# A change to a kernel

A Trainium2 kernel in raw Bass. Each change is traced through the code before it is run; then its result is given, and at the end why.

## The inputs

From the reference program:

~~~python
D_MODEL = 2048
BATCH = 1
SEQ = 256
DEPTH = 1
ATTN_WIDTH = D_MODEL // 2
HEAD_DIM_ATTN = 128
N_HEADS_ATTN = ATTN_WIDTH // HEAD_DIM_ATTN
DILATION_PATTERNS = ((128, 1), (512, 4), (2048, 16))
RET_WIDTH = D_MODEL // 2
N_HEADS_RET = 4
RET_V_DIM = RET_WIDTH // N_HEADS_RET
RET_QK_DIM = RET_V_DIM // 2
RET_CHUNK = 128
MIX_WIDTH = ATTN_WIDTH + RET_WIDTH
IN_SPLIT_SIZES = (ATTN_WIDTH, ATTN_WIDTH, ATTN_WIDTH, ATTN_WIDTH,
                  N_HEADS_RET * RET_QK_DIM, N_HEADS_RET * RET_QK_DIM, RET_WIDTH, RET_WIDTH)
IN_PROJ_WIDTH = sum(IN_SPLIT_SIZES)
IN_SPLIT_IDX = tuple(int(i) for i in np.cumsum(IN_SPLIT_SIZES)[:-1])
NORM_EPS = 1e-6
MASK_VALUE = -1e30
DEPTH_2 = 2
N_A = DEPTH_2 // 2
N_B = DEPTH_2 - N_A
A_QK_DIM = 128
A_V_DIM = 2 * A_QK_DIM
A_HEADS = D_MODEL // A_V_DIM
A_WIDTH = A_HEADS * A_V_DIM
B_HEAD_DIM = 128
B_HEADS = D_MODEL // B_HEAD_DIM
B_WIDTH = B_HEADS * B_HEAD_DIM
BLOCK = 128
NEG = -1e30
EPS = 1e-5
_drawn_inputs = setup_inputs
def setup_inputs(seed=0):
    out = dict(first_inputs(seed))
    for name, value in second_inputs(seed + 1).items():
        if name != "x":
            out[name + "_2"] = value
    return out
def setup_inputs(seed=0):
    import zlib
    import numpy as np
    out = dict(_drawn_inputs(seed))
    spreads = {}
    factors = {'norm_gain': 8.0,
     'b_ada': 3.62,
     'final_gain': 2.694,
     'b_mod_2': 5.839,
     'a_lam_k2_2': 8.0,
     'a_subln_g_2': 8.0,
     'kv_b_mod_2': 8.0}
    for name, (base, spread) in spreads.items():
        noise = np.random.default_rng([zlib.crc32(name.encode()), seed]).standard_normal(out[name].shape)
        drawn = base * np.exp(spread * noise) if base else spread * noise
        out[name] = __import__('jax').numpy.asarray(drawn.astype(out[name].dtype))
    for name, factor in factors.items():
        out[name] = (out[name] * factor).astype(out[name].dtype)
    return out
~~~

## The kernel

This version passes the check below. Parts that the changes do not touch are left out, as marked.

~~~python
import math
from contextlib import ExitStack
import numpy as np
import concourse.bass as bass
from concourse import mybir
F32 = mybir.dt.float32
F32R = mybir.dt.float32r
ALU = mybir.AluOpType
ACT = mybir.ActivationFunctionType
P = 128
D = 2048
SEQ = 256
TT = SEQ // P
KT = D // P
CHUNK = 512
STEP_KT = 2
STEPS = KT // STEP_KT
# ... lines 18 to 20 left out
TURN_BANKS = 4
TURNS = KT // 2
# ... lines 23 to 38 left out
MODS = 11
# ... lines 40 to 42 left out
PAIR_STEPS = 2 * STEPS
STEP_HALVES = (2, 5, 8, 11, 14, 17, 20, 23, 25, 27, 29, 31, 33, 35, 37)
STEP_AT = [{h: s for s, h in enumerate(STEP_HALVES)}] + 2 * [{2 * s: s for s in range(1, 19)}]
# ... lines 46 to 51 left out
TILE_ROUNDS = ((0, 0), (0, 1), (0, 2), (1, 0), (1, 1), (1, 2), (0, 3), (1, 3))
BY_ACT = (1, 2, 4, 5, 7)
BY_HALVES = (0, 3, 6)
TURN_PAIR = (0, 7, 9, 17, 19, 23, 27)
FORGET_PAIR = 21
FORGET_COPY, FORGET_TURN, FORGET_SIGMOID = 4, 6, 11
FORGET_SUMS = 2
TURN_BEGINS = {6: 1, 16: 3, 22: 5, 26: 6}
# ... lines 60 to 65 stand in the diff
DECAY_BEGIN, DECAY_EXP, DECAY_MIDDLE, DECAY_LN, DECAY_END = (4, 13), (4, 14), (4, 15), (5, 0), (5, 1)
DECAY_TABLE_AT = {(5, 3): 0, (5, 4): 1, (5, 5): 2, (5, 6): 3}
SPLIT_FORGET_AT = (17, 10)
FIRST_PAIR = 3
# ... lines 70 to 109 left out
VEC_GAIN, VEC_BIAS = 0, KT
VEC_FINAL = VEC_BIAS + MODS * KT
VEC_LN_G, VEC_LN_B = VEC_FINAL + KT, VEC_FINAL + 2 * KT
VECS = VEC_FINAL + 3 * KT
# ... lines 114 to 203 left out
def two_blocks(nc, a, out):
    UNITS = [DIL_HEADS + RET_HEADS, 2 * DIFF_HEADS, FOX_HEADS]
# ... lines 206 to 220 left out
    T = t_uses(UNITS, has_probs)
    ROOTS = [("x",)]
    for layer in range(3):
# ... lines 224 to 227 left out
    with ExitStack() as ctx:
# ... lines 229 to 232 left out
        def sem(name):
            return ctx.enter_context(nc.semaphore(name))
        resid = sb("resid", [P, TT, D])
        act_parts = sb("act_parts", [P, KT, 2, SEQ], F32R)
        act_hi, act_lo = act_parts[:, :, 0], act_parts[:, :, 1]
# ... lines 238 to 242 left out
        Q, K, V = 0, 1, 2
        heads = area[:].rearrange("p w t (u n) -> p w (t u) n", n=SEQ)
# ... lines 245 to 250 left out
        vecs = sb("vecs", [P, VECS])
        products = sb("products", [P, MODS, KT])
        mod = sb("mod", [P, MODS, KT])
        scales = sb("scales", [P, 4, KT])
        kv_shift = sb("kv_shift", [P, KT])
        qk_t = sb("qk_t", [P, 2, 4 * P])
        probs = sb("probs", [P, 4 * 384])
        probs_t = sb("probs_t", [P, 2, 4 * P])
# ... lines 259 to 284 left out
        side = sb("side", [P, 2, CHUNK])
# ... lines 286 to 301 left out
        rows_landed = sem("rows_landed")
# ... lines 303 to 306 left out
        half_used = sem("half_used")
# ... lines 308 to 325 left out
        t_free = sem("t_free")
        turned = sem("turned")
        turned_hi = sem("turned_hi")
        turned_lo = sem("turned_lo")
# ... lines 330 to 347 left out
        scales_ready = sem("scales_ready")
# ... lines 349 to 360 left out
        resid_ready = sem("resid_ready")
# ... lines 362 to 364 left out
        x_squared = sem("x_squared")
        x_meaned = sem("x_meaned")
        meaned = sem("meaned")
        def spare(n):
# ... lines 369 to 374 stand in the diff
        def wait(eng, s, value):
            if isinstance(value, int) and value <= 0:
                return
            eng.wait_ge(s, value)
# ... lines 379 to 381 left out
        x_half = [slice(n * D // 2, (n + 1) * D // 2) for n in range(2)]
        half_sums = (most_squares, square_sums)
        c_row, ones = area[0:1, V, 0], side[0:1, 0, 0:P]
        def decay_table(h):
            return area[:, K, h // 2, 1024 + (h % 2) * 512:1024 + (h % 2) * 512 + 512]
        def decay_other(h):
            return decay_table(h + 1) if h + 1 < RET_HEADS else side[:, 1]
# ... lines 389 to 409 left out
        def row_of(v):
            return v.rearrange("(a n) -> a n", a=1).broadcast_to([P, v.shape[0]])
        def row_slot(g):
            return g % GEMV_RING
        def gemv_slot(g):
            i = row_slot(g)
            row = gw[:, i].rearrange("p (t n) -> p t n", t=TT)
            if g < 2:
                return row, gw_landed[i], 16
            if g < HEAD_TILES:
                return row, front_landed[i], 16 * (g // GEMV_RING + (i == 2))
            return row, gw_landed[i], 16 * (g // GEMV_RING + 1 - HEAD_TILES // GEMV_RING)
        def mod_at(g):
            return (g % 2, g // 2) if g < HEAD_TILES else (g // KT, g % KT)
        ret_qk = area[:, Q, :, 1024:2048].rearrange("p t (h c e) -> p t c h e", c=2, e=HEAD)
# ... lines 425 to 429 left out
        def part_scale(q):
            return QK_SCALE if q in (0, 1, 7) else 1.0
        def turn_bank(m, r):
# ... lines 433 to 438 stand in the diff
        def unit_bank(unit):
            return acc_banks[unit % 4]
        def root_at(layer, s):
            u = s - 3
            return u if 0 <= u < UNITS[layer] and is_normed(layer, u) else None
        def steps_of(pair, half):
            for layer in range(3):
                at = half + PAIR_STEPS * (pair - ATTENTION_PAIR[layer])
# ... lines 447 to 450 left out
        MOD_SRC = ([(a["t_ada"], D * i) for i in range(3)] + [(a["t_mod0"], D * i) for i in range(3)]
                   + [(a["t_kv_mod"], D * i) for i in range(2)] + [(a["t_mod1"], D * i) for i in range(3)])
        DECAY_LOADS, DECAY_LOADS_AT, BIAS_LOADS_AT = 4, 60, 56
        gate_rows = nc.dram_tensor("gate_rows", (3, D), F32, kind="Internal").ap()
        next_silus = nc.dram_tensor("next_silus", (D,), F32, kind="Internal").ap()
# ... lines 456 to 458 left out
        def _(sp):
            sp.dma_start(c_row, a["c"]).then_inc(c_landed[0], 16)
            for n, landed in enumerate((x_begun[1], x_landed[1])):
                sp.dma_start(resid[:, 1, x_half[n]], a["x"][0, P:2 * P, x_half[n]]).then_inc(landed, 16)
            sp.dma_start(vecs[:], a["t_vecs"]).then_inc(vecs_landed, 16)
# ... lines 464 to 471 left out
            def load_row(g):
# ... lines 473 to 475 left out
                src, row = MOD_SRC[b]
                sp.dma_start(dst, src[row + k * P:row + (k + 1) * P].rearrange("p (t n) -> p t n", t=TT)
                             ).then_inc(landed, 16)
            for k in range(FRONT_STEPS):
# ... lines 480 to 483 left out
                wait(sp, half_used, k - SLOTS + 1)
# ... lines 485 to 495 left out
            with sp.Fori(0, WEIGHT_CHUNKS) as i:
                for j in range(STEPS):
                    k = FRONT_STEPS + j
                    sp.wait_ge(half_used, i * STEPS + (k - SLOTS + 1))
                    load_step(i * (STEPS * P) + k * P, j)
            for n in range(2 * TT):
                tt, cols = n // 2, slice(n % 2 * D // 2, (n % 2 + 1) * D // 2)
                sp.wait_ge(resid_ready, 2 * TT + n + 1)
                sp.dma_start(out[0, tt * P:(tt + 1) * P, cols], resid[:, tt, cols]).then_inc(stored, 16)
            sp.wait_ge(stored, 16 * 2 * TT)
        @block.gpsimd
        def _(pool):
            pool.memset(minus_half[:], -0.5).then_inc(consts_ready, 1)
            def load(g):
# ... lines 510 to 512 left out
                if g == 3 * KT + GEMV_RING - 1:
                    pool.wait_ge(gemv_used, 3 * KT)
                    pool.wait_ge(c_stored, 16)
                    pool.dma_start(c_act[:], row_of(next_silus)).then_inc(c_landed[1], 16)
                b, k = mod_at(g)
                src, row = MOD_SRC[b]
# ... lines 519 to 595 left out
        def _(pe):
# ... lines 597 to 649 left out
            def turn_round(m, src, r):
                wait(pe, turned_lo, TURNS * (m - 1) + (r - TURN_BANKS + 1 if r >= TURN_BANKS else 0))
                bank = turn_bank(m, r)
                for k in range(2):
                    for tt in range(TT):
                        kt = 2 * r + k
                        last = nc.tensor.transpose(bank[:, k * SEQ + tt * P:k * SEQ + (tt + 1) * P],
                                                   src[:, tt, kt * P:(kt + 1) * P], ident[:])
                last.then_inc(turned, 1)
            def half(p, h):
# ... lines 660 to 667 left out
                pe.wait_ge(lo_ready, PAIR_STEPS * p + h + 1)
                products(c, j)
            def unit_half(p, h):
# ... lines 671 to 675 left out
                pe.wait_ge(lo_ready, PAIR_STEPS * p + h + 1)
# ... lines 677 to 688 left out
                last.then_inc(half_used, 1)
            def products(c, j):
# ... lines 691 to 693 left out
                last.then_inc(half_used, 1)
# ... lines 695 to 703 left out
            def tiled_pair(p):
                for h in range(PAIR_STEPS - COVER):
                    half(p, h)
                for tt in range(TT):
                    for j in range(STEPS - COVER, STEPS):
                        if tt == TT - 1 and j == STEPS - 2:
                            first_rounds(NORM_PAIR.index(p))
                        if tt == 0:
                            pe.wait_ge(lo_ready, PAIR_STEPS * p + STEPS + j + 1)
# ... lines 713 to 715 left out
                        if tt == TT - 1:
                            last.then_inc(half_used, 1)
                    if tt == 0:
                        last.then_inc(tile_done, 1)
            def last_pair(p):
# ... lines 721 to 723 left out
                for tt in range(TT):
                    for j in range(STEPS):
                        if tt == 0:
                            pe.wait_ge(lo_ready, PAIR_STEPS * p + STEPS + j + 1)
                        for k in range(STEP_KT):
                            last = tile_products(1, j, k, tt, early_hi[:, j] if j < LEAD else None)
                        if tt == TT - 1:
                            last.then_inc(half_used, 1)
                    if tt == 0:
                        last.then_inc(tile_done, 1)
            def first_rounds(layer):
                pe.wait_ge(t_free, T["end", layer])
                pe.wait_ge(normed, 2 * TT * layer + 1)
                m = TURN_PAIR.index(NORM_PAIR[layer] + 1)
                tile_round(m, 0)
                tile_round(m, 1)
# ... lines 740 to 745 stand in the diff
                                               resid[:, tt, kt * P:(kt + 1) * P], ident[:])
                last.then_inc(turned, 1)
            def normed_pair(m, layer):
                p = TURN_PAIR[m]
                done = TURNS * (m - 1)
                def tile_step(j, tt):
                    if tt == 0:
                        pe.wait_ge(lo_ready, PAIR_STEPS * p + j + 1)
# ... lines 754 to 756 left out
                def tile_ready(j, tt):
                    i = TILE_ROUNDS.index((tt, j // 2))
# ... lines 759 to 762 left out
                    else:
                        pe.wait_ge(turned_hi, done + i + 1)
                        pe.wait_ge(turned_lo, done + i + 1)
# ... lines 766 to 777 left out
                for j in range(COVER):
                    tile_ready(j, 1)
                    tile_step(j, 1).then_inc(half_used, 1)
# ... lines 781 to 786 left out
                for h in range(COVER, PAIR_STEPS):
                    if h < STEPS:
                        pe.wait_ge(turned_hi, done + TURNS)
                        pe.wait_ge(turned_lo, done + TURNS)
# ... lines 791 to 803 stand in the diff
                        pe.wait_ge(finished, OUT0[layer] + OUTS[layer])
                    pe.wait_ge(gated, 8 * layer + TT * (2 * r * P // CHUNK + 1))
                    turn_round(m, area[:, y_place(layer)], r)
            def begun_pair(p):
                m = TURN_PAIR.index(p)
                for h in range(PAIR_STEPS):
                    if p in UNIT_PAIRS and h in (0, 2):
                        pe.wait_ge(turned_hi, TURNS * (m - 1) + (h + 2) * TURNS // 4)
                        pe.wait_ge(turned_lo, TURNS * (m - 1) + (h + 2) * TURNS // 4)
                    elif p not in UNIT_PAIRS and h < STEPS:
                        pe.wait_ge(turned_hi, TURNS * (m - 1) + h + 1)
                        pe.wait_ge(turned_lo, TURNS * (m - 1) + h + 1)
                    half(p, h)
                    turn_rounds(p, h)
            def plain_pair(p):
                for h in range(PAIR_STEPS):
# ... lines 820 to 835 left out
            def scores_step(layer, s):
                units, u0 = UNITS[layer], UNIT0[layer]
                if layer == 0 and s < units:
                    u = s
                    pe.wait_ge(evacuated, 10 if u < 4 else 12 if u < DIL_HEADS else 20)
                    wait(pe, t_free, T[("qk", layer, u)])
# ... lines 842 to 848 left out
                if 0 <= s - 1 < units:
                    u = s - 1
                    if layer == 0:
                        pe.wait_ge(t_free, T[("qk", layer, u)] + 1)
# ... lines 853 to 867 left out
            def values_step(layer, s):
                units, u0, o0 = UNITS[layer], UNIT0[layer], OUT0[layer]
                if has_probs(layer, s - 2):
                    u = s - 2
                    pe.wait_ge(t_free, T[("probs", layer, u)])
# ... lines 873 to 961 left out
        def _(act):
            for n, landed in enumerate((x_begun[0], x_landed[0])):
                act.dma_start(resid[:, 0, x_half[n]], a["x"][0, 0:P, x_half[n]]).then_inc(landed, 16)
            act.dma_start(ident[:], a["t_ident"]).then_inc(ident_landed, 16)
            act.dma_start(next_c, a["c_2"].rearrange("a (k p) -> (a k) p", p=P)).then_inc(c_begun, 16)
            def split_high(half, j, landed):
                b = j % LEAD
                act.wait_ge(raw_landed[j % SLOTS], landed)
                wait(act, half_used, half + (1 - LEAD))
                nc.scalar.copy(w_hi[:, b], raw[:, j % SLOTS]).then_inc(hi_ready, 1)
# ... lines 972 to 975 left out
            def decay_powers(n):
# ... lines 977 to 981 left out
                nc.scalar.activation(decay_other(n), side[:, 1], ACT.Exp,
                                     scale=decay[:, 4 + n:5 + n]).then_inc(decay_exped, 1)
            def keep(dst_of, scale):
                def copy_out(i, p0, c):
                    for tt in range(TT):
                        nc.scalar.activation(dst_of(i, p0, c, tt), acc_banks[2 * c + tt][:], ACT.Copy,
                                             scale=scale).then_inc(evacuated, 1)
                return copy_out
            def silu_gate(layer):
                def copy_out(i, p0, c):
                    if p0 == GATE_PAIR[0]:
                        act.wait_ge(decay_used, RET_HEADS)
                    for tt in range(TT):
                        wait(act, gated, i * 4 + (8 * layer + 4 * (p0 - GATE_PAIR[layer]) + 2 * c + tt - 1))
                        nc.scalar.activation(side[:, tt], acc_banks[2 * c + tt][:], ACT.Silu).then_inc(evacuated, 1)
                return copy_out
            def split_early(p, h):
                act.wait_ge(raw_landed[h], 16 * (2 * p + 1))
                nc.scalar.copy(early_hi[:, h], raw[:, h]).then_inc(hi_ready, 1)
            def split_late(p, n):
                act.wait_ge(raw_landed[COVER + n], 16 * (2 * p + 2))
                nc.scalar.copy(late_hi[:, n], raw[:, COVER + n]).then_inc(hi_ready, 1)
# ... lines 1004 to 1009 left out
            def tile_round(m, n, i, shift):
# ... lines 1011 to 1020 left out
                act.wait_ge(turned, TURNS * (m - 1) + i + 1)
                act_at = BY_ACT.index(i)
                if act_at >= 3:
                    act.wait_ge(turned_lo, TURNS * (m - 1) + BY_ACT[act_at - 3] + 1)
                full = spare(act_at)
                for k in range(4):
                    kt = 4 * q + k
                    last = nc.scalar.activation(full[:, k * P:(k + 1) * P], turn_bank(m, i)[:, k * P:(k + 1) * P],
                                                ACT.Identity, scale=scales[:, n, kt:kt + 1],
                                                bias=shift[:, kt:kt + 1])
                last.then_inc(tile_shifted_act, 1)
                act.wait_ge(tile_shifted_act, len(BY_ACT) * layer + act_at + 1)
                nc.scalar.copy(act_hi[:, 4 * q:4 * q + 4, tt * P:(tt + 1) * P],
                               full.rearrange("p (k t) -> p k t", k=4)).then_inc(turned_hi, 1)
            def turn_tiles(m, n, shift):
                act.wait_ge(scales_ready, n)
                def split(j):
                    k = PAIR_STEPS * TURN_PAIR[m] + j
                    act.wait_ge(raw_landed[j], 16 * (k // SLOTS + 1))
                    act.wait_ge(half_used, k + 1 - 2 * LEAD)
                    nc.scalar.copy(w_hi[:, j % LEAD], raw[:, j]).then_inc(hi_ready, 1)
                split_early(TURN_PAIR[m], 2)
                tile_round(m, n, 0, shift)
                split_early(TURN_PAIR[m], 3)
                tile_round(m, n, 1, shift)
# ... lines 1046 to 1051 stand in the diff
                tile_round(m, n, 5, shift)
# ... lines 1053 to 1058 stand in the diff
                for j in range(STEPS):
                    act.wait_ge(raw_landed[j], 16 * (2 * p + 2))
                    if j >= LEAD:
                        act.wait_ge(half_used, PAIR_STEPS * p + j + 1)
                    nc.scalar.copy(early_hi[:, j] if j < LEAD else w_hi[:, j % LEAD], raw[:, j]).then_inc(hi_ready, 1)
            def pair(i, p0, copy_out):
                for h in range(PAIR_STEPS):
# ... lines 1066 to 1070 left out
                    if p0 in NORM_PAIR and h >= PAIR_STEPS - LEAD:
                        if h + LEAD - PAIR_STEPS < EARLY_IN_PAIR:
                            split_early(p0 + 1, h + LEAD - PAIR_STEPS)
                    elif p0 in NORM_PAIR and h >= PAIR_STEPS - COVER:
                        split_late(p0, h + COVER - PAIR_STEPS)
                    elif static and p0 - 1 in NORM_PAIR and h < LEAD:
                        pass
                    else:
                        chunk_halves(i, 2, 2 * p0 + (h + LEAD) // STEPS, [(h + LEAD) % STEPS])
# ... lines 1080 to 1085 stand in the diff
                        sigmoid_ln(0, 2 * RET_HEADS)
                    if (p0, h) in DECAY_TABLE_AT:
                        decay_powers(DECAY_TABLE_AT[p0, h])
                    if (p0, h) == LAMBDA_AT:
# ... lines 1090 to 1094 left out
                    if static and (p0, h) == (FORGET_PAIR + 1, FORGET_SUMS):
                        act.wait_ge(t_ready, T[("sums",)] + 1)
                        nc.scalar.copy(forget_rows, t_bank[0:FOX_HEADS, 0:SEQ]).then_inc(t_free, 1)
                        act.wait_ge(t_free, T[("sums",)] + 1)
# ... lines 1099 to 1105 left out
                    elif copy_out and j == STEPS - 1:
                        act.wait_ge(half_used, i * 16 + (16 * p0 + h + 1))
                        copy_out(i, p0, c)
            def keep_unit_low(p, h):
                unit, _ = unit_of(p, h)
                act.wait_ge(half_used, PAIR_STEPS * p + h + 1)
                wait(act, unit_kept, unit - 3)
                nc.scalar.activation(unit_low[:, unit % 4], unit_bank(unit)[:, SEQ:2 * SEQ], ACT.Copy,
# ... lines 1114 to 1134 stand in the diff
                act.wait_ge(weighed, OUT0[layer] + OUTS[layer])
                act.wait_ge(gate_stored, 16 * (layer + 1))
                act.dma_start(area[:, K, 0], row_of(gate_rows[layer])).then_inc(gate_landed, 16)
            def norm_rows(layer):
                gain, shift = row_places(layer)
# ... lines 1140 to 1147 stand in the diff
                    u = s
                    act.wait_ge(t_ready, T[("qk", layer, u)] + 1)
                    wait(act, scored, u0 + u - 1 if u >= 2 else u0)
                    nc.scalar.copy(qk_t[:, u % 2], t_bank[:]).then_inc(t_free, 1)
            def exp_step(layer, s):
                units, u0, o0 = UNITS[layer], UNIT0[layer], OUT0[layer]
                if 0 <= s - 1 < units and not is_ret(layer, s - 1):
# ... lines 1155 to 1159 left out
                    elif u >= 4:
                        act.wait_ge(finished, o0 + u - 3)
                    for tt, (c0, c1) in enumerate(blocks(layer)):
                        nc.scalar.activation(p[:, c0:c1], p[:, c0:c1], ACT.Exp, scale=-1.0,
# ... lines 1164 to 1172 left out
            def values_step(layer, s):
                if has_probs(layer, s - 2):
# ... lines 1175 to 1177 left out
                    act.wait_ge(t_ready, T[("probs", layer, u)] + 1)
                    wait(act, weighed, o0 + h - 1 if h >= 2 else o0)
                    nc.scalar.copy(probs_t[:, h % 2, 0:w], t_bank[:, 0:w]).then_inc(t_free, 1)
# ... lines 1181 to 1195 left out
            def load_row(u):
                act.wait_ge(forget_stored, 32)
                act.dma_start(forget_bias(u), row_of(forget_sums[u])).then_inc(row_landed[u % 2], 16)
# ... lines 1199 to 1204 left out
            def lambda_loads():
                act.wait_ge(turned_lo, TURNS * 2)
                for n, name in enumerate(("a_lam_q1_2", "a_lam_q2_2", "a_lam_k1_2", "a_lam_k2_2")):
                    act.dma_start(probs[:, n * HEAD:(n + 1) * HEAD], row_of(a[name][0])).then_inc(lambda_landed, 16)
                act.dma_start(subln[:], row_of(a["a_subln_g_2"][0])).then_inc(lambda_landed, 16)
            def forget_loads():
                act.wait_ge(weighed, OUT0[1] + OUTS[1])
                act.dma_start(w_forget.rearrange("p k n -> p (k n)"), a["t_forget"]).then_inc(forget_landed, 16)
                act.dma_start(b_forget[:], row_of(a["kv_b_f_2"])).then_inc(forget_landed, 16)
# ... lines 1214 to 1235 left out
            def head_kt(kt):
# ... lines 1237 to 1239 left out
                scale, shift = scales[:, 0, kt:kt + 1], mod[:, ADA_SHIFT, kt:kt + 1]
                def high():
                    nc.scalar.activation(act_hi[:, kt].rearrange("p (t n) -> p t n", t=TT), src, ACT.Identity,
                                         scale=scale, bias=shift).then_inc(head_hi, 1)
# ... lines 1244 to 1248 left out
                nc.scalar.activation(side[:, kt % 2, 0:SEQ].rearrange("p (t n) -> p t n", t=TT), src, ACT.Identity,
                                     scale=scale, bias=shift).then_inc(head_shifted, 1)
# ... lines 1251 to 1266 left out
            def keep_part(n):
                for q in closed_at(n, 0):
                    act.wait_ge(half_used, n + 1)
                    for tt in range(TT):
                        nc.scalar.activation(part(q, tt), banks[2 * bank_of(q, 0) + tt][:], ACT.Copy,
                                             scale=part_scale(q)).then_inc(parted, 1)
# ... lines 1273 to 1333 left out
        def _(dve):
# ... lines 1335 to 1357 left out
            def gemv_step(g):
# ... lines 1359 to 1365 left out
                nc.vector.tensor_tensor_reduce(out=w, in0=w, in1=c_act[:].rearrange("p (t n) -> p t n", t=TT),
                                               scale=1.0, scalar=0.0, op0=ALU.mult,
# ... lines 1368 to 1446 left out
            def finish_mod(b):
                dve.wait_ge(gemv_used, KT * (b + 1))
                nc.vector.tensor_tensor(mod[:, b], products[:, b], vecs[:, VEC_BIAS + KT * b:VEC_BIAS + KT * (b + 1)],
                                        ALU.add).then_inc(mod_ready, 1)
            def gate_y(layer):
                heads = ((4, 8, 10, 12), (2, 4, 6, 8), (4, 8, 12, 16))[layer]
                def take(i, p0, c):
                    p1 = p0 - GATE_PAIR[layer]
                    dve.wait_ge(finished, OUT0[layer] + heads[2 * p1 + c])
                    for tt in range(TT):
                        y = area[:, y_place(layer), tt, bass.ds(i * (2 * CHUNK) + (2 * p1 + c) * CHUNK, CHUNK)]
                        dve.wait_ge(evacuated, evac_at(p0) + 2 * c + tt + 1)
                        nc.vector.tensor_tensor(y, y, side[:, tt], ALU.mult).then_inc(gated, 1)
# ... lines 1460 to 1468 left out
            def gate_chunk(layer, p0, c):
                dve.wait_ge(half_used, PAIR_STEPS * p0 + STEPS * (c + 1))
# ... lines 1471 to 1474 left out
            def sum_chunk(layer, p0, c):
                n = 2 * (p0 - OUT_PAIR[layer]) + c
                cols = chunk_cols(layer, p0, c)
                for tt in range(TT):
                    x = resid[:, tt, cols]
                    dve.wait_ge(evacuated, evac_at(p0) + 2 * c + tt + 1)
                    nc.vector.scalar_tensor_tensor(out=x, in0=x, scalar=DN_ALPHA if layer else 1.0, in1=side[:, tt],
                                                   op0=ALU.mult, op1=ALU.add).then_inc(summed, 1)
                if layer == 0:
                    return
                for tt in range(TT):
                    dve.wait_ge(summed, 8 * layer + 2 * n + tt + 1)
                    nc.vector.bn_stats(stats[:, tt, n], resid[:, tt, cols]).then_inc(measured, 1)
            def last_pair(p0):
# ... lines 1489 to 1491 left out
                def low(j):
                    dve.wait_ge(hi_ready, PAIR_STEPS * p0 + STEPS + j + 1)
# ... lines 1494 to 1499 left out
                dve.wait_ge(half_used, PAIR_STEPS * p0 + STEPS)
# ... lines 1501 to 1511 left out
                for tt in range(TT):
                    dve.wait_ge(summed, 8 * 2 + 4 + tt + 1)
                    nc.vector.bn_stats(stats[:, tt, 2], resid[:, tt, first_col]).then_inc(measured, 1)
                low(LEAD + 3)
                gain, shift = row_places(2)
                half_row = [slice(n * D // 2, (n + 1) * D // 2) for n in range(2)]
                cols = slice(D - CHUNK, D)
                for tt in range(TT):
                    if tt == 0:
                        dve.wait_ge(tile_done, 3)
                    else:
                        dve.wait_ge(half_used, PAIR_STEPS * PAIRS)
                    nc.vector.tensor_tensor(side[:, tt], acc_banks[2 * c + tt][:], area[:, K, 0, cols], ALU.mult
                                            ).then_inc(evacuated, 1)
                    dve.wait_ge(evacuated, evac_at(p0) + 2 * c + tt + 1)
                    nc.vector.scalar_tensor_tensor(out=resid[:, tt, cols], in0=resid[:, tt, cols], scalar=DN_ALPHA,
                                                   in1=side[:, tt], op0=ALU.mult, op1=ALU.add).then_inc(summed, 1)
                    dve.wait_ge(summed, 8 * 2 + 6 + tt + 1)
                    nc.vector.bn_stats(stats[:, tt, 3], resid[:, tt, cols]).then_inc(measured, 1)
                    dve.wait_ge(measured, TT + 8 + 6 + tt + 1)
# ... lines 1532 to 1538 stand in the diff
                                                       op0=ALU.subtract, op1=ALU.mult).then_inc(normed, 1)
                    dve.wait_ge(root_ready, ROOTS["norm", 2, tt] + 1)
                    for n, x in enumerate(half_row):
                        dve.wait_ge(normed, 4 * TT + 2 * tt + n + 1)
                        nc.vector.scalar_tensor_tensor(out=resid[:, tt, x], in0=resid[:, tt, x],
                                                       scalar=rstd[:, tt:tt + 1], in1=shift[:, x],
                                                       op0=ALU.mult, op1=ALU.add).then_inc(resid_ready, 1)
            def pair(p, take=None):
                gemv = gemv_steps(p)
                for h in range(PAIR_STEPS):
                    if (p, h) == (22, STEPS):
                        scale_turn(3, mod[:, B_SHIFT], B_SCALE)
# ... lines 1551 to 1577 left out
                    if (p, h) == (FORGET_PAIR, FORGET_COPY):
                        dve.wait_ge(t_ready, T[("forget_rows",)] + 1)
                        for n, used in enumerate((forget_copied, t_free)):
                            cols = slice(n * P, (n + 1) * P)
                            nc.vector.tensor_copy(side[0:FOX_HEADS, 0, cols], t_bank[0:FOX_HEADS, cols]
# ... lines 1583 to 1594 left out
            def keep_unit(unit):
                which, u, scale = unit_place(unit)
                dve.wait_ge(unit_low_kept, unit + 1)
                nc.vector.scalar_tensor_tensor(out=heads[:, which, u], in0=unit_bank(unit)[:, 0:SEQ], scalar=scale,
# ... lines 1599 to 1626 stand in the diff
                nc.vector.tensor_tensor(act_lo[:, 2 * r:2 * r + 2], side[:, r % 2].rearrange("p (k t) -> p k t", k=2),
# ... lines 1628 to 1635 stand in the diff
                dve.wait_ge(turned_hi, TURNS * (m - 1) + r + 1)
                nc.vector.tensor_tensor(act_lo[:, 2 * r:2 * r + 2],
                                        banks[4 + r % TURN_BANKS][:].rearrange("p (k t) -> p k t", k=2),
                                        act_hi[:, 2 * r:2 * r + 2].bitcast(F32), ALU.subtract).then_inc(turned_lo, 1)
            def square_most():
                dve.wait_ge(chunk_squared, 3 * TT)
                link(nc.vector.tensor_tensor(most_squares[:], chunk_squares[:, :, 0], chunk_squares[:, :, 1], ALU.add))
                link(nc.vector.tensor_tensor(most_squares[:], most_squares[:], chunk_squares[:, :, 2], ALU.add))
                link(nc.vector.tensor_scalar(most_squares[:], most_squares[:], 1.0 / D, NORM_EPS, ALU.mult, ALU.add))
            def norm_pair_end(layer, m, n, shift, scale):
                p0 = NORM_PAIR[layer]
                cols = slice(D - CHUNK, D)
                x = resid[:, :, cols]
                steps = PAIR_STEPS * (p0 + 1)
                turn_shift = kv_shift if layer else shift
                def gate_tile(tt):
                    if tt == 0:
                        dve.wait_ge(tile_done, layer + 1)
                    else:
                        dve.wait_ge(half_used, steps)
                    nc.vector.tensor_tensor(side[:, tt], acc_banks[2 + tt][:], area[:, K, 0, cols], ALU.mult
                                            ).then_inc(evacuated, 1)
                def sum_tile(tt):
                    dve.wait_ge(evacuated, evac_at(p0) + 2 + tt + 1)
                    nc.vector.scalar_tensor_tensor(out=x[:, tt], in0=x[:, tt], scalar=DN_ALPHA if layer else 1.0,
                                                   in1=side[:, tt], op0=ALU.mult, op1=ALU.add).then_inc(summed, 1)
# ... lines 1662 to 1670 left out
                def spread_tile(tt):
                    if layer == 0:
                        dve.wait_ge(measured, tt + 1)
                        nc.vector.scalar_tensor_tensor(out=mean_sq[:, tt:tt + 1], in0=chunk_squares[:, tt, 3:4],
                                                       scalar=1.0 / D, in1=most_squares[:, tt:tt + 1], op0=ALU.mult,
                                                       op1=ALU.add).then_inc(var_ready, 1)
# ... lines 1677 to 1689 left out
                def shift_halves(i):
                    tt, q = TILE_ROUNDS[i]
                    dve.wait_ge(turned, TURNS * (m - 1) + i + 1)
# ... lines 1693 to 1700 left out
                def low_halves(i):
# ... lines 1702 to 1707 left out
                    dve.wait_ge(turned_hi, TURNS * (m - 1) + i + 1)
                    second = (slice(None), slice(4 * q + 2, 4 * q + 4), slice(tt * P, (tt + 1) * P))
                    nc.vector.tensor_tensor(act_lo[second], full[:, 2:4], act_hi[second].bitcast(F32), ALU.subtract
                                            ).then_inc(turned_lo, 1)
                def low_round(i):
                    tt, q = TILE_ROUNDS[i]
                    dve.wait_ge(turned_hi, TURNS * (m - 1) + i + 1)
                    tile = (slice(None), slice(4 * q, 4 * q + 4), slice(tt * P, (tt + 1) * P))
                    nc.vector.tensor_tensor(act_lo[tile], spare(BY_ACT.index(i)).rearrange("p (k t) -> p k t", k=4),
                                            act_hi[tile].bitcast(F32), ALU.subtract).then_inc(turned_lo, 1)
# ... lines 1718 to 1749 left out
                shift_halves(3)
# ... lines 1751 to 1753 left out
                shift_halves(6)
                low_round(5)
                low_halves(6)
                chunk_halves(0, 2, chunk, (6,))
                low_round(7)
                chunk_halves(0, 2, chunk, (7,))
# ... lines 1760 to 1772 stand in the diff
                    layer, u = step[0], step[1] - 3
                    if 0 <= u < UNITS[layer] and is_normed(layer, u):
                        finish_normed(layer, u)
            def finish_normed(layer, u):
# ... lines 1777 to 1815 left out
            def scores_step(layer, s):
                units, u0 = UNITS[layer], UNIT0[layer]
                if 0 <= s - 1 < units:
# ... lines 1819 to 1821 left out
                    if layer == 0 and u >= 3:
                        if is_ret(layer, u - 3):
                            dve.wait_ge(weighed, OUT0[layer] + u - 2)
                        else:
                            dve.wait_ge(t_ready, T[("probs", layer, u - 3)] + 1)
                    if layer == 1 and u >= 4:
                        dve.wait_ge(t_ready, T[("probs", layer, (u - 4) | 1)] + 1)
                    if layer == 2 and u >= 4:
                        dve.wait_ge(t_ready, T[("probs", layer, u - 4)] + 1)
                    if is_ret(layer, u):
                        nc.vector.tensor_tensor(p, s_bank[:], decay_table(u - DIL_HEADS), ALU.mult).then_inc(maxed, 2)
                    else:
# ... lines 1834 to 1846 left out
                        for tt, (c0, c1) in enumerate(blocks(layer)):
                            nc.vector.tensor_tensor_reduce(
                                out=p[:, c0:c1], in0=s_bank[:, c0:c1], in1=b[:, c0:c1], scale=-1.0, scalar=FLT_MAX,
                                op0=ALU.add, op1=ALU.min, accum_out=neg_max[:, u % 4, tt:tt + 1]).then_inc(maxed, 1)
# ... lines 1851 to 1856 left out
            def sigmoid_middle(n, cols):
                _, _, e, w, _, d, one = sigmoid_rows(cols)
                dve.wait_ge(sigmoid_to_dve, 2 * n + 1)
                nc.vector.tensor_scalar(w, e, 1.0, None, ALU.add).then_inc(sigmoid_to_act, 1)
# ... lines 1861 to 1938 left out
        for i, (q, kt) in enumerate(units):
# ... lines 1940 to 1977 left out
~~~

## The check

Each version is built for the chip and then run in the instruction-level simulator with its race detector on. The run must end, and the outputs must be finite and agree with the reference within bounds. A version can fail by a data race, a semaphore race, a deadlock, NaN or inf, wrong values, a read of memory that it has not written, or a refusal by the build. The simulator fills memory that was never written with NaN and refuses most reads of bytes that still belong to an earlier tile.

## Change 1, to the kernel above

~~~diff
--- before.py
+++ after.py
@@ -60,6 +60,8 @@
 TURN_ENDS = {7: 1, 17: 3, 27: 6}
 GATED_ROUNDS = 6
 TURN_END_AT = 2
+TURN_KEPT, KEPT_FROM = 5, 4
+SHIFT_ROW_AT = (19, 8)
 NORM_ROW_AT = {(10, 3): (0, 0), (10, 10): (0, 1), (20, 3): (1, 0), (20, 10): (1, 1)}
 SQUARES_AT = {(7, 11): 0, (8, 3): 1, (8, 12): 2}
 LAMBDA_AT = (13, 6)
@@ -369,6 +371,7 @@
             return probs[:, n % 3 * CHUNK:(n % 3 + 1) * CHUNK]
         chunk_squared = sem("chunk_squared")
         tile_shifted = sem("tile_shifted")
+        x_kept = sem("x_kept")
         first_hi = sem("first_hi")
         first_lo = sem("first_lo")
         tile_shifted_act = sem("tile_shifted_act")
@@ -433,6 +436,10 @@
             return banks[4 + r % TURN_BANKS]
         def row_places(layer):
             return area[:, K, 1], area[:, Q, 1]
+        shift_halves = (probs_t[:].rearrange("p a n -> p (a n)"), probs[:, 0:D // 2])
+        x_turned = heads[:, Q]
+        def turned_before(m):
+            return TURNS * (m - 1 - (m > TURN_KEPT))
         def y_place(layer):
             return V if layer else Q
         unit_low = qk_t[:].rearrange("p a (b n) -> p (a b) n", n=SEQ)
@@ -740,6 +747,8 @@
             def tile_round(m, i):
                 tt, q = TILE_ROUNDS[i]
                 wait(pe, turned_lo, TURNS * (m - 1) + (i - TURN_BANKS + 1 if i >= TURN_BANKS else 0))
+                if m == KEPT_FROM and i >= TURN_BANKS:
+                    pe.wait_ge(x_kept, i - TURN_BANKS + 1)
                 for k in range(4):
                     kt = 4 * q + k
                     last = nc.tensor.transpose(turn_bank(m, i)[:, k * P:(k + 1) * P],
@@ -791,13 +800,9 @@
                     half(p, h)
             def turn_rounds(p, h):
                 for m, r in rounds_at(p, h):
-                    layer = {1: 0, 3: 1, 6: 2}.get(m)
-                    if layer is None:
-                        if r == 0:
-                            pe.wait_ge(t_free, T[("sums",)] + 1)
-                            pe.wait_ge(resid_ready, 2 * TT)
-                        turn_round(m, resid, r)
+                    if m == TURN_KEPT:
                         continue
+                    layer = {1: 0, 3: 1, 6: 2}[m]
                     if r == 0:
                         pe.wait_ge(t_free, T["end", layer])
                         pe.wait_ge(maxed, 2 * (UNIT0[layer] + UNITS[layer]))
@@ -1046,6 +1051,8 @@
                 split(4)
                 tile_round(m, n, 2, shift)
                 split(5)
+                if m == KEPT_FROM:
+                    keep_rounds(m, range(TURN_BANKS))
                 tile_round(m, n, 3, shift)
                 tile_round(m, n, 4, shift)
                 split(6)
@@ -1053,6 +1060,16 @@
                 tile_round(m, n, 6, shift)
                 tile_round(m, n, 7, shift)
                 split(7)
+                if m == KEPT_FROM:
+                    keep_rounds(m, range(TURN_BANKS, TURNS))
+            def keep_rounds(m, rounds):
+                for i in rounds:
+                    tt, q = TILE_ROUNDS[i]
+                    if i == 0:
+                        act.wait_ge(half_used, PAIR_STEPS * TURN_PAIR[m])
+                    act.wait_ge(turned, turned_before(m) + i + 1)
+                    nc.scalar.copy(x_turned[:, 4 * q:4 * q + 4, tt * P:(tt + 1) * P],
+                                   turn_bank(m, i)[:].rearrange("p (k t) -> p k t", k=4)).then_inc(x_kept, 1)
             def last_pair(p):
                 for h in range(STEPS - LEAD):
                     chunk_halves(0, 2, 2 * p, [h + LEAD])
@@ -1080,6 +1097,10 @@
                     if step:
                         exp_step(*step)
                         values_step(*step)
+                    if (p0, h) == SHIFT_ROW_AT:
+                        late_shift_row()
+                    if (p0, h) == (22, 0):
+                        act.wait_ge(resid_ready, 2 * TT)
                     if static and (p0, h) in SQUARES_AT:
                         square_chunk(SQUARES_AT[p0, h])
                     if (p0, h) == DECAY_LN:
@@ -1114,21 +1135,21 @@
                                      scale=unit_place(unit)[2]).then_inc(unit_low_kept, 1)
             def turn_rounds(p, h):
                 for m, r in rounds_at(p, h):
-                    if m == 5:
+                    if m == TURN_KEPT:
                         act.wait_ge(scales_ready, 3)
-                        turn_round(m, 3, r, mod[:, B_SHIFT])
+                        act.wait_ge(half_used, PAIR_STEPS * p + h + 1)
+                        turn_round(m, 3, r, kv_shift)
                     else:
                         plain_round(m, r)
             def plain_round(m, r):
-                act.wait_ge(turned, TURNS * (m - 1) + r + 1)
+                act.wait_ge(turned, turned_before(m) + r + 1)
                 nc.scalar.copy(act_hi[:, 2 * r:2 * r + 2], banks[4 + r % TURN_BANKS][:].rearrange(
                     "p (k t) -> p k t", k=2)).then_inc(turned_hi, 1)
             def turn_round(m, n, r, shift):
-                act.wait_ge(turned, TURNS * (m - 1) + r + 1)
+                act.wait_ge(x_kept, TURNS)
                 for k in range(2):
                     kt = 2 * r + k
-                    last = nc.scalar.activation(act_hi[:, kt], turn_bank(m, r)[:, k * SEQ:(k + 1) * SEQ],
-                                                ACT.Identity, scale=scales[:, n, kt:kt + 1],
+                    last = nc.scalar.activation(act_hi[:, kt], x_turned[:, kt], ACT.Identity, scale=scales[:, n, kt:kt + 1],
                                                 bias=shift[:, kt:kt + 1])
                 last.then_inc(turned_hi, 1)
             def gate_rows_of(layer):
@@ -1140,8 +1161,13 @@
                 act.wait_ge(weighed, OUT0[layer] + OUTS[layer])
                 act.dma_start(gain, row_of(a["final_gain"] if layer == 0 else a["ln_g_2"][layer - 1])
                               ).then_inc(rows_landed, 16)
-                if layer:
+                if layer == 1:
+                    act.dma_start(shift_halves[0], row_of(a["ln_b_2"][0, 0:D // 2])).then_inc(rows_landed, 16)
+                elif layer == 2:
                     act.dma_start(shift, row_of(a["ln_b_2"][layer - 1])).then_inc(rows_landed, 16)
+            def late_shift_row():
+                act.wait_ge(turned_lo, TURNS * KEPT_FROM)
+                act.dma_start(shift_halves[1], row_of(a["ln_b_2"][0, D // 2:D])).then_inc(rows_landed, 16)
             def scores_step(layer, s):
                 u0 = UNIT0[layer]
                 if layer == 0 and s < UNITS[layer]:
@@ -1532,7 +1558,7 @@
                     link(nc.vector.bn_aggr(moments[:, tt], stats[:, tt]))
                     nc.vector.tensor_scalar(mean_sq[:, tt:tt + 1], moments[:, tt, 1:2], EPS, None, ALU.add
                                             ).then_inc(var_ready, 1)
-                    dve.wait_ge(rows_landed, 16 * 5)
+                    dve.wait_ge(rows_landed, 16 * 6)
                     for x in half_row:
                         nc.vector.scalar_tensor_tensor(out=resid[:, tt, x], in0=resid[:, tt, x],
                                                        scalar=moments[:, tt, 0:1], in1=gain[:, x],
@@ -1599,28 +1625,24 @@
                                                in1=unit_low[:, unit % 4], op0=ALU.mult, op1=ALU.add
                                                ).then_inc(unit_kept, 1)
             def scale_turn(n, shift, scale):
-                gain = {0: VEC_GAIN, 1: VEC_FINAL, 2: VEC_LN_G}.get(n)
+                gain = {1: VEC_FINAL, 2: VEC_LN_G, 3: VEC_LN_G}[n]
                 dve.wait_ge(mod_ready, scale - 1)
-                if n == 2:
+                if n >= 2:
                     b = vecs[:, VEC_LN_B:VEC_LN_B + KT]
                     link(nc.vector.scalar_tensor_tensor(out=kv_shift[:], in0=mod[:, scale], scalar=1.0, in1=b,
                                                         op0=ALU.add, op1=ALU.mult))
                     link(nc.vector.tensor_tensor(kv_shift[:], kv_shift[:], shift, ALU.add))
                     shift = kv_shift[:]
-                if gain is None:
-                    nc.vector.tensor_scalar(scales[:, n], mod[:, scale], 1.0, None, ALU.add).then_inc(scales_ready, 1)
-                else:
-                    nc.vector.scalar_tensor_tensor(out=scales[:, n], in0=mod[:, scale], scalar=1.0,
-                                                   in1=vecs[:, gain:gain + KT], op0=ALU.add, op1=ALU.mult
-                                                   ).then_inc(scales_ready, 1)
+                nc.vector.scalar_tensor_tensor(out=scales[:, n], in0=mod[:, scale], scalar=1.0,
+                                               in1=vecs[:, gain:gain + KT], op0=ALU.add, op1=ALU.mult
+                                               ).then_inc(scales_ready, 1)
                 dve.wait_ge(scales_ready, n)
                 return shift
             def turn_round(m, n, r, shift):
                 dve.wait_ge(turned_hi, TURNS * (m - 1) + r + 1)
                 for k in range(2):
                     kt = 2 * r + k
-                    nc.vector.tensor_scalar(side[:, r % 2, k * SEQ:(k + 1) * SEQ],
-                                            turn_bank(m, r)[:, k * SEQ:(k + 1) * SEQ],
+                    nc.vector.tensor_scalar(side[:, r % 2, k * SEQ:(k + 1) * SEQ], x_turned[:, kt],
                                             scales[:, n, kt:kt + 1], shift[:, kt:kt + 1], ALU.mult, ALU.add
                                             ).then_inc(shifted, 1)
                 dve.wait_ge(shifted, 2 * (r + 1))
@@ -1628,8 +1650,8 @@
                                         act_hi[:, 2 * r:2 * r + 2].bitcast(F32), ALU.subtract).then_inc(turned_lo, 1)
             def turn_rounds(p, h):
                 for m, r in rounds_behind(p, h):
-                    if m == 5:
-                        turn_round(m, 3, r, mod[:, B_SHIFT])
+                    if m == TURN_KEPT:
+                        turn_round(m, 3, r, kv_shift)
                     else:
                         plain_round(m, r)
             def plain_round(m, r):
@@ -1760,13 +1782,15 @@
             def norm_row(layer, tt):
                 gain, shift = row_places(layer)
                 x = resid[:, tt]
-                dve.wait_ge(rows_landed, 16 * (1, 3, 5)[layer])
+                dve.wait_ge(rows_landed, 16 * (1, 4, 6)[layer])
                 dve.wait_ge(normed, 2 * (TT * layer + tt + 1))
                 if layer == 0:
                     nc.vector.tensor_tensor(x, x, gain, ALU.mult).then_inc(resid_ready, 1)
                 else:
                     link(nc.vector.tensor_tensor(x, x, gain, ALU.mult))
-                    nc.vector.tensor_tensor(x, x, shift, ALU.add).then_inc(resid_ready, 1)
+                    for n, row in enumerate(shift_halves):
+                        last = nc.vector.tensor_tensor(x[:, x_half[n]], x[:, x_half[n]], row, ALU.add)
+                    last.then_inc(resid_ready, 1)
             def finish_late(p, h):
                 step = steps_of(*divmod(PAIR_STEPS * p + h - 1, PAIR_STEPS))
                 if step:
~~~

### Trace

1. The diff, hunk by hunk.
- Constants: TURN_KEPT = 5, KEPT_FROM = 4, SHIFT_ROW_AT = (19, 8); new semaphore `x_kept`.
- New views: `shift_halves` (`probs_t`, 1024 columns; `probs[:, 0:1024]`), `x_turned = heads[:, Q]`, `turned_before`.
- PE `tile_round`: waits `x_kept` for m = 4, i ≥ 4.
- PE `turn_rounds`: turn 5 dropped, with its waits on `t_free`, `resid_ready`, `turned_lo` and its 8 `turned` increments.
- ACT `turn_tiles`: `keep_rounds` copies banks 4 to 7 into `x_turned`.
- ACT `pair`: `late_shift_row` at (19, 8); `resid_ready` ≥ 4 at (22, 0).
- ACT and DVE `turn_round`: read `x_turned` and `kv_shift`.
- `norm_rows`, `norm_row`, `last_pair`: split shift row; `rows_landed` counts.
- `scale_turn`: n = 3 rewrites `kv_shift`.

2. Counts of `turned`. TURNS = 8, TURN_PAIR[4] = 19, TURN_PAIR[5] = 23. `turned_before` gives 0 for m = 1, 16 for m = 3, 24 for m = 4, and 8·(6−1−1) = 32 for m = 6. PE now increments in turns 1, 2, 3, 4 (reaching 32), then turn 6 (33 to 40). `plain_round(6, r)` waits 33 to 40, which fits. `turned_hi` and `turned_lo` still count turn 5 (33 to 40), so `TURNS * (m - 1)` stays right for them.

3. Does the `x_kept` cycle hang? PE rounds 0 to 3 of turn 4 wait only `turned_lo` ≥ 24 by the printed lines. ACT `keep_rounds(4, range(4))` waits `half_used` ≥ 16·19 = 304, met when pair 18 ends, and `turned` ≥ 25 to 28. It then raises `x_kept` to 4. PE round 4 needs `x_kept` ≥ 1 and `turned_lo` ≥ 25; round 7 needs 4 and 28. DVE `turned_lo` 28 needs `turned_hi` ≥ 28, from ACT `tile_round(…, 3, …)`, which follows the keep block. The order of PE rounds 2 and 3 against `tile_step` lies in lines 766 to 777, left out. ACT did `split(4)` and `split(5)` before the keep block, so the printed lines show no cycle.

4. Banks: who touches `turn_bank(4, i)` and when? Round i uses bank 4 + i % 4. BY_HALVES = (0, 3, 6) are rounds that DVE reads in `shift_halves(i)` after `dve.wait_ge(turned, 24 + i + 1)`. The new keep copy of round 3 reads all of bank 7 after `act.wait_ge(turned, 28)`. DVE `shift_halves(3)` is released by the same value, 28. `keep_rounds` has no wait on `tile_shifted` or `turned_lo`. It stands before ACT `tile_round(m, n, 3, shift)`, so any wait in that function's lines 1011 to 1020 comes too late for round 3. The Trainium skill, "PSUM — Partial Sum Buffer", states that two engines on one bank and quadrant collide even when both only read. The body of `shift_halves` (1693 to 1700) is left out, so the DVE read of bank 7 is not printed. The collision is possible but not shown. For rounds 0 and 6 the keep copy follows ACT's own `tile_round`.

5. PE overwrite of banks 4 to 7 in rounds 4 to 7 is ordered behind the keep reads by `pe.wait_ge(x_kept, i - TURN_BANKS + 1)`. Is the second block (rounds 4 to 7, `x_kept` 5 to 8) ordered before the next PE writes to those banks? PE never waits `x_kept` ≥ 5 in the printed lines. The later weight halves need `lo_ready`, which follows ACT splits placed after the keep block. Those splits increment `hi_ready` on their own completion, and the ACT queue is first-in first-out. `unit_bank` uses `acc_banks`, whose mapping is left out. Turn 6 waits `turned_lo` ≥ 40, which follows ACT `turn_round` behind `x_kept` ≥ 8, and that closes turn 6. Other PE writers of banks 4 to 7 (`t_bank` and `s_bank` among them) have their placement left out.

6. `x_turned` occupies all of `area[:, Q]`: 2 × 2048 columns seen as 16 rows of 256. This covers `area[:, Q, 1]`, the old shift row, hence its move. Earlier readers include layer 1's scores on PE, long behind `half_used` ≥ 304. `y_place(1)` is V, not Q. The next writer is `keep_unit` into `heads[:, Q, u]` for layer 2, computed from turn 5's result in pair 23 onward. `begun_pair` waits `turned_lo` ≥ 32 + 4 at h = 0 and ≥ 40 at h = 2. A unit closing before h = 2 would write row u = 0, which round 0 read (`turned_lo` 33), so it is covered. All eight (tt, q) rounds are kept, so every byte is written before `act.wait_ge(x_kept, TURNS)` passes.

7. `shift_halves[1] = probs[:, 0:1024]` overlaps `spare(0)` and `spare(1)`. `late_shift_row` waits `turned_lo` ≥ 32, the last `low_round(7)` of turn 4, so the spare readers are done. `norm_row(1, tt)` runs at (20, 3) and (20, 10) after `rows_landed` ≥ 64. Layer 2's scores write `probs` later on DVE, after the `link` waits of `scale_turn(3, …)` at (22, 8), which follow `norm_row` on the same engine. `shift_halves[0] = probs_t` is loaded after `weighed` ≥ OUT0[1] + OUTS[1]. ACT rewrites `probs_t` only after `resid_ready` ≥ 4 at (22, 0), which closes that reuse. Inside `norm_pair_end` the local `def shift_halves` shadows the name harmlessly, since `norm_row` is outside it.

8. `rows_landed` totals: layer 0 gives 16; layer 1 gain and first half give 48; the late half gives 64; layer 2 gives 96. The waits are 16, 64 and 96, all full totals. The late DMA is issued while the two earlier ones have not been waited for, but no wait sits at 32 or 48 in the printed lines. The old wait at 48 was in `norm_row` only. Layer 2's loads come after `weighed`, far behind the wait at 64. No ambiguous wait appears.

9. `kv_shift` rewrite at (22, 8). `scale_turn(3, …)` waits only `mod_ready`. ACT's reads of `kv_shift` in turn 4 end with `tile_shifted_act`, then the `turned_hi` copy, which DVE `low_round(7)` waited on at 32. ACT's turn 5 reads follow `scales_ready` ≥ 3, and `link` orders the two writes before the incrementing instruction. DVE waits `scales_ready` ≥ 3 itself.

10. Writes to `act_hi` in turn 5. The removed PE turn gave ordering through `turned`; `half_used` ≥ 16·22 + h + 1 replaces it. Round r overwrites kt = 2r, 2r+1, last read at step j = r of pair 22's second chunk, h = 8 + r. `rounds_at` is left out. DVE `act_lo` writes follow `turned_hi`. The forget projection's readers at pair 21 precede on PE.

11. Values. Old turn 5 computed (x̂·g + b)(1 + s) + shift from the finished `resid`. Turn 4 transposes `resid` before `norm_row` applies gain and shift, matching turn 4's use of VEC_LN_G and VEC_LN_B. The new form x̂·g(1+s) + b(1+s) + shift is the same expression. `scale_turn(0)` would now miss the dictionary; no printed call uses 0.

12. Removed wait: `pe.wait_ge(resid_ready, 2 * TT)` has no PE successor, since PE no longer reads `resid` there. The removed `t_free` wait guarded bank reuse by turn 5, which is gone.

13. Weighing. Counts, values and SBUF reuse close on printed lines. The open item is step 4: the keep copy of round 3 reads bank 7 on the same `turned` value that releases DVE `shift_halves(3)`, with no ordering wait. `low_halves` works on `full[:, 2:4]`, which indicates DVE fills it from the bank. This unordered pair is possible on every schedule and is the first fault met. The forecast is a PSUM bank conflict, with a pass the next likeliest outcome.

Verdict before the run: it fails with a data race (chance of passing: 40 in 100).

### Result

The version failed with a data race.

~~~text
PsumBankConflict: PSUM bank conflict (core 0): Activation READ(bank7) and the earlier DVE READ(bank7) both use PSUM bank 7, partitions 0-31, and nothing orders them: the earlier instruction is DVE instruction #1054 and engine Activation is only synchronized with DVE instructions through #1049.
Prior Instruction I-12957 : DVE TensorScalarPtr out=[dt.float32@side_set+896:[[1024, 128], [1, 128]]] in=[dt.float32@bank7_set+384:[[512, 128], [1, 128]], dt.float32@scales_set+35:[[64, 128], [1, 1]], dt.float32@kv_shift_set+3:[[16, 128], [1, 1]]] op0=AluOpType.mult reverse0=False op1=AluOpType.add reverse1=False apply_transpose=False is_tensor_scalar_addr=False is_scalar_tensor_tensor=False is_tensor_tensor_scan=False negate_second_output=False  update:S[tile_shifted]++1
Current Instruction I-10244 : ACT TensorCopy wait:S[turned]>=28 out=[dt.float32@area_set+128:[[12288, 128], [256, 4], [1, 128]]] in=[dt.float32@bank7_set:[[512, 128], [1, 512]]]  update:S[x_kept]++1
~~~

## Trying a fix

Step 4 found it: the keep copy of round 3 (`turned` >= 28, `x_kept`) reads bank 7 before ACT's own `tile_round(m, n, 3, shift)`, unordered against DVE #1054, the `tile_shifted` read at `bank7_set+384`. That copy has to follow `tile_round` 3.

~~~diff
--- before.py
+++ after.py
@@ -1053,6 +1053,8 @@
                 split(5)
                 if m == KEPT_FROM:
-                    keep_rounds(m, range(TURN_BANKS))
+                    keep_rounds(m, range(TURN_BANKS - 1))
                 tile_round(m, n, 3, shift)
+                if m == KEPT_FROM:
+                    keep_rounds(m, range(TURN_BANKS - 1, TURN_BANKS))
                 tile_round(m, n, 4, shift)
                 split(6)
~~~

ACT's round 3 likely waits for DVE's shifted values before its high copy, so the bank 7 copy then follows DVE's reads, as rounds 0 and 6 already do. `x_kept` keeps its order and total. Only PE round 7 needs `x_kept` >= 4, and it already needs `turned_lo` >= 28 behind `tile_round` 3, so no new cycle arises. The remaining risk is a hidden fault in the reuse of `probs`, `probs_t` or `heads[:, Q]` through left-out lines. Chance of passing: 71 in 100.

The patched version passed the check.

The run confirms that moving the round 3 copy behind ACT's `tile_round` 3 removes the reported conflict and that the moved `x_kept` increment causes no deadlock; the patched version was not run on a chip. The patch cures the fault and gives up only the early copy of round 3. The forecast guessed at left-out lines of `tile_round`, also in "as rounds 0 and 6 already do".

## Why change 1 failed

The rule is in the Trainium skill, "PSUM — Partial Sum Buffer": two engines must not access one bank and quadrant at once, even when both only read.

Before the change, ACT had no separate copy of the bank to make, and that version passed; the lines of `tile_round` that handle round 3 are left out, so whether ACT read bank 7 there, and behind which wait, is not printed.

A chip would be harmed when the two reads overlap: the skill page reports a collision error and wrong data for colliding readers.

The trace in hindsight. Step 4 decided it. The run confirms the DVE bank read that steps 4 and 13 inferred from left-out lines.

Step 3 is false in "wait only `turned_lo` ≥ 24": `first_rounds` also waits `t_free` and `normed` ≥ 2·2·1 + 1 = 5 before rounds 0 and 1.

Steps 3, 5, 6, 7 and 10 rested partly on left-out lines (round order, bank mapping, `UNIT_PAIRS`, `ATTENTION_PAIR`, `rounds_at`); step 12's purpose for the `t_free` wait was a guess. Step 13 is therefore false in "close on printed lines": the SBUF reuse of steps 6, 7 and 10 did not close on printed lines alone. The trace named no second fault, and the run showed none. The patched version keeps those lines, so these doubts close for the simulator; on a chip, not run.

To carry over. When a change adds a second engine's read of a PSUM bank, list every access by another engine to that bank and quadrant, starting with those released by the same PE semaphore value, and check that each is ordered against the new read, in either direction, directly or through a chain of waits on completion. Two reads of one bank and quadrant collide as well.
